# A change to a kernel

A Trainium2 kernel in raw Bass. Each change is traced through the code before it is run; then its result is given, and at the end why.

## The inputs

From the reference program:

~~~python
D_MODEL = 1024
BATCH = 1
SEQ = 256
DEPTH = 2
HEAD_DIM = 64
N_HEADS = D_MODEL // HEAD_DIM
N_KV_HEADS = 4
GROUP = N_HEADS // N_KV_HEADS
ROPE_THETA = 10000.0
RMS_EPS = 1e-6
NEG_INF = -1e30
POS_INF = 1e30
IDX_HEADS = 8
IDX_DIM = HEAD_DIM
DSA_TOPK = 256
DSA_Q_BLOCK = 128
CMP_LEN = 32
CMP_STRIDE = 16
CMP_HIDDEN = 256
SLC_LEN = 64
SLC_TOPN = 16
WINDOW = 512
NSA_Q_BLOCK = 64
N_NSA_BRANCH = 3
D_FF = 256 * ((8 * D_MODEL // 3 + 255) // 256)
N_EXPERTS = 8
TOP_K_EXPERTS = 2
D_FF_EXPERT = 7 * D_MODEL // 2
N_A_LAYERS = max(1, DEPTH // 2)
N_B_LAYERS = DEPTH - N_A_LAYERS
N_DENSE_LAYERS = (DEPTH + 1) // 2
N_MOE_LAYERS = DEPTH // 2
A_WIDTHS = (N_HEADS * HEAD_DIM, N_KV_HEADS * HEAD_DIM, N_KV_HEADS * HEAD_DIM, IDX_HEADS * IDX_DIM, IDX_DIM, IDX_HEADS)
A_IN = sum(A_WIDTHS)
B_IN = N_HEADS * HEAD_DIM + N_NSA_BRANCH * N_HEADS
KV_WIDTH = 2 * N_NSA_BRANCH * N_KV_HEADS * HEAD_DIM
F32 = jnp.float32
DEPTH_2 = 1
GRID_W = 64
CTX_LEN = 256
D_MIX = D_MODEL
def setup_inputs(seed=0):
    out = dict(first_inputs(seed))
    for name, value in second_inputs(seed + 1).items():
        if name != "x":
            out[name + "_2"] = value
    return out
def setup_inputs(seed=0):
    import zlib
    import numpy as np
    out = dict(_drawn_inputs(seed))
    spreads = {}
    factors = {'kv_gain': 3.488,
     'b_kv_ada': 8.0,
     'g_post_ffn_2': 4.748,
     'conv_b_2': 8.0,
     'mlstm_skip_2': 3.585,
     'b_router_group_2': 2.72,
     'b_router_expert_2': 8.0}
    for name, (base, spread) in spreads.items():
        noise = np.random.default_rng([zlib.crc32(name.encode()), seed]).standard_normal(out[name].shape)
        drawn = base * np.exp(spread * noise) if base else spread * noise
        out[name] = jnp.asarray(drawn.astype(out[name].dtype))
    for name, factor in factors.items():
        out[name] = (out[name] * factor).astype(out[name].dtype)
    return out
~~~

## The kernel

This version passes the check below. Parts that the changes do not touch are left out, as marked.

~~~python
import math
from contextlib import ExitStack
import numpy as np
import concourse.bass as bass
from concourse import mybir
F32 = mybir.dt.float32
I32 = mybir.dt.int32
ACT = mybir.ActivationFunctionType
ALU = mybir.AluOpType
AX = mybir.AxisListType.X
P = 128
D = 1024
KT = D // P
# ... lines 14 to 39 left out
PACK = [
# ... lines 41 to 43 left out
    ("before", P), ("iota", 96), ("part", 1),
    ("attn_gain", 2 * KT), ("ffn_gain", 2 * KT), ("kv_gain", KT), ("final_gain", KT),
    ("g_pre_mix", KT), ("g_post_mix", KT), ("g_pre_ffn", KT), ("g_post_ffn", KT),
    ("b_ada", 96), ("b_kv_ada", 16), ("b_ada_2", 48), ("c", KT), ("c2", KT * 2),
# ... lines 48 to 60 left out
def program(nc, A, out):
    with ExitStack() as ctx:
# ... lines 63 to 74 left out
        hT = sb("hT", [P, KT, T])
        uT = sb("uT", [P, KT, T])
# ... lines 77 to 88 left out
        psum = ctx.enter_context(nc.psum_tensor("psum", [P, 8, 512], F32))
        def pk(name, *dims):
            o, w = OFF[name]
            ap = pack[:, o:o + w]
            if dims:
                ap = ap.rearrange(f"p (a b) -> p a b", a=dims[0])
            return ap
        def ar(o, n):
            return arena[:, o:o + n]
# ... lines 98 to 140 left out
        act2 = uT.rearrange("p a n -> p (a n)").rearrange("p (a n) -> p a n", a=4)
# ... lines 142 to 161 left out
        class Mix:
            def __init__(self, tag, E, F, N, U, nslot, tab):
# ... lines 164 to 175 left out
                flat = uT.rearrange("p a n -> p (a n)")
# ... lines 177 to 184 left out
                return 2 if self.CH * self.U % 2 and c == 0 else 1
        mix = [Mix("m1", E1, F1, 96, 1, 7, posi[:, 0:64]), Mix("m2", E2, F2, 96, 1, 3, posi[:, 64:128])]
        by_token = sq.rearrange("p a n -> p (a n)").rearrange("p (t n) -> p t n", t=NT)
        res = sem("results")
        act_took = sem("act_took"); dve_took = sem("dve_took")
        vec = sem("vector_steps")
        consts = sem("consts_ready")
        s_cact = sem("c_activated")
        s_hT = sem("h_ready")
        s_ang = sem("angles_ready"); s_trig = sem("trig_ready")
        s_sq = sem("squares_ready"); s_norm = sem("normed"); s_part = sem("blocks_scaled")
        s_sqc = sem("context_squares"); s_normc = sem("context_normed")
        s_rope = sem("roped")
        s_relused = sem("relu_used")
        s_scored = sem("scored"); s_exp = sem("exponentials"); s_prob = sem("probs_normed")
        s_pv = sem("pv_done"); s_otook = sem("heads_taken")
        s_mod = sem("mods_ready")
        s_g = sem("gate_done"); s_u = sem("up_done"); s_sg = sem("silu_done")
        s_hid = sem("hidden_ready"); s_dn = sem("down_done"); s_y = sem("y_taken")
        s_xb = sem("windows_ready")
        s_top = sem("top_found"); s_e = sem("top_exponential"); s_lg = sem("gates_by_token")
        s_a = sem("choices_ready"); s_tab = sem("tables_ready")
        s_fin = sem("final_rows")
        s_ctxT = sem("context_ready"); s_pad = sem("pads_zero"); s_blk = sem("blocks_ready")
        s_conv = sem("convolved"); s_act2 = sem("conv_activated")
        s_soft = sem("log_sigmoid_in"); s_softd = sem("log_sigmoid_out"); s_rows = sem("gate_rows_in")
        s_decay = sem("context_decays"); s_lat = sem("latent_rows_ready"); s_kw = sem("keys_weighted")
        s_max = sem("row_maxima"); s_gcol = sem("gate_columns_in"); s_gcold = sem("gate_columns_out")
        s_pexp = sem("gate_exponentials"); s_sm = sem("gated_scores"); s_var = sem("variances")
        s_std = sem("deviations"); s_hn = sem("heads_normed"); s_m = sem("mlstm_ready"); s_p2 = sem("pack2_in")
        ones = onesk
        ident = pk("ident")
        stream, state = [], {"slot": 0}
        landed = [0] * NSLOT
        place, freed = {}, {}
        def add(name, src, a, b, rel=None, slot=None):
            if slot is None:
                slot = state["slot"]
                state["slot"] = (slot + 1) % NSLOT
            landed[slot] += 1
            place[name] = (slot, 16 * landed[slot], a, b)
            freed[name] = rel
            stream.append((name, src))
        def kcols(w, c0, c1):
# ... lines 229 to 239 stand in the diff
        for n in range(2):
            add_cols(f"wout.{n}", A["a_w_out"][0], 512 * n, 512 * n + 512)
        def add_ffn(tag, wg, wu, wd, F, half, behind):
            for c in range(-(-F // 512)):
                f0, f1 = 512 * c, min(512 * c + 512, F)
                end = half + -(-f1 // 256)
                add_cols(f"{tag}.g{c}", wg, f0, f1, rel=(s_g, end))
                add_cols(f"{tag}.u{c}", wu, f0, f1, rel=(s_u, end))
                for n, w, k in (behind[c] if c < len(behind) else ()):
                    add_cols(f"{n}.{k}", w, 512 * k, 512 * k + 512)
                add(f"{tag}.d{c}", wd[f0:f1, :].rearrange("(k p) n -> p k n", p=P), (f1 - f0) // P, D,
                    rel=(s_dn, end))
        add_ffn("ffn", A["ffn_w_gate"][0], A["ffn_w_up"][0], A["ffn_w_down"][0], D_FF, 0, batches)
        HALVES0 = D_FF // 256
        for n in range(3):
            add_cols(f"wkv.{n}", A["w_kv"], 512 * n, 512 * n + 512)
        for n, w in (("w1k", "cmp_w1_k"), ("w1v", "cmp_w1_v")):
            add(n, A[w].rearrange("(k p) n -> p k n", p=P), 16, 256)
        for n, (c0, c1) in enumerate(((0, 512), (512, 1024), (1024, 1072))):
            add_cols(f"wq.{n}", A["b_w_q"][0], c0, c1)
        for c in range(12):
            add_cols(f"ada2.{c}", A["w_ada_2"][0], 512 * c, 512 * c + 512)
        for n in range(2):
            add_cols(f"bout.{n}", A["b_w_out"][0], 512 * n, 512 * n + 512)
        BEFORE_MOE1 = len(stream)
        SLOT1 = state["slot"]
        for j in range(7):
            mix[0].slots.append((SLOT1 + j) % NSLOT if j < 6 else NSLOT)
        AFTER_MOE1 = len(stream)
        add("ctx2", A["ctx_2"][0].rearrange("(t p) n -> p t n", p=P), NT, D)
        for n in range(3):
            add_cols(f"win2.{n}", A["w_in_2"][0], 512 * n, 512 * n + 512)
        for n in range(2):
            add_cols(f"out2.{n}", A["w_out_2"][0], 512 * n, 512 * n + 512)
        mix[1].slots = [(state["slot"] + i) % NSLOT for i in range(3)]
        def slot_view(slot, a, b):
            v = ring[:, slot, :] if slot < NSLOT else slot7
            return v[:, 0:a * b].rearrange("p (a b) -> p a b", a=a)
        def tile_chunk(m, u, c, r):
            M = mix[m]
            if m == 0:
                n = 3 * c + r
                return M.slots[n % 7], n % 7, 3, n // 7 + 1
            return M.slots[3 * u + r], 3 * u + r, 1, 1
        for n, nm in enumerate([f"ada0.{c}" for c in range(12)] + [f"{n}.{c}" for n, _, c in ada_rest]):
            freed[nm] = (s_acc, n + 1)
        jobs = []
        taken = {"A": 0, "V": 0}
        took_sem = {"A": act_took, "V": dve_took}
        seen = {"A": 0, "V": 0}
        mark = {}
        def open_job(pe, label, who):
            n = len(jobs)
            if n >= len(RR):
                _, w, k = jobs[n - len(RR)]
                pe.wait_ge(took_sem[w], k)
            taken[who] += 1
            jobs.append((label, who, taken[who]))
            mark.setdefault(label, []).append((took_sem[who], taken[who]))
            return psum[:, RR[n % len(RR)], :], mark[label][-1]
        def next_job(eng, label, who):
            n = [i for i, j in enumerate(jobs) if j[1] == who][seen[who]]
            assert jobs[n][0] == label, (jobs[n], label)
            seen[who] += 1
            eng.wait_ge(res, n + 1)
            return psum[:, RR[n % len(RR)], :]
        def b3(ap, a):
            return ap.rearrange("p (a n) -> p a n", a=a)
        def bc(ap, a):
            return ap.rearrange("p (a n) -> p a n", a=1).to_broadcast([ap.shape[0], a, ap.shape[1]])
        ATT = {"dsa": 32, "nsa": 96}
        att_base = {"dsa": 0, "nsa": 32}
        def att_units(kind):
            if kind == "dsa":
                return [(h, t, 0, P * (t + 1)) for h in range(NH) for t in range(NT)]
            return [(h, t, b, NCMP if b == 0 else P * (t + 1)) for h in range(NH) for t in range(NT) for b in range(3)]
        cw = ar(3072, 1024).rearrange("p (i g n) -> p i g n", i=2, g=4)
        abv = ar(1024, 2048).rearrange("p (t c g n) -> p t c g n", t=2, c=2, g=4)
        M_SCALE = DH ** -0.5
        def srange(j, t):
            return (0, P * (t + 1)) if j < MH else (P * t, T)
        def mlstm_units():
            return [(j, t) for j in range(8) for t in range(NT)]
        def M(i):
            return mods[:, KT * i:KT * i + KT]
        def M2(i, which):
            return mods[:, 112:208].rearrange("p (a w) -> p a w", w=2)[:, KT * i:KT * i + KT, which]
# ... lines 327 to 333 stand in the diff
        @block.tensor
        def _(pe):
            def chunk(name):
                slot, val, a, b = place[name]
                pe.wait_ge(land[slot], val)
                return ring[:, slot, 0:a * b].rearrange("p (a b) -> p a b", a=a)
            def column_sums(n, acc, base):
                pe.wait_ge(s_acc, n)
                for j in range(4):
                    mm = pe.matmul(psum[:, 0, base + j:base + j + 1], acc[:, P * j:P * j + P], ones[:, 0:1],
                                   start=True, stop=True)
                mm.then_inc(s_sums, 1)
            def ada2_step(s):
                c, k = s // KT, s % KT
                if c < 12:
                    if k == 0:
                        ada2_step.w = chunk(f"ada2.{c}")
                        if c >= 2:
                            pe.wait_ge(s_rowc, c - 1)
                    r = HD * (c % 2)
                    mm = pe.matmul(psum[r:r + 2, 0, :], c2[:, k, :], ada2_step.w[:, k, :], start=(k == 0), stop=(k == KT - 1),
                                   skip_group_check=True)
                    if k == KT - 1:
                        mm.then_inc(s_row, 1)
                        freed[f"ada2.{c}"] = (s_row, c + 1)
                if s >= 10 and (s - 10) % KT == 0:
                    c = (s - 10) // KT
                    r = HD * (c % 2)
                    b, _ = open_job(pe, "acol", "V")
                    pe.wait_ge(s_rowc, c + 1)
                    for j in range(4):
                        mm = pe.transpose(b[:, 2 * j:2 * j + 2], tmp[r:r + 2, 0, P * j:P * j + P], ident[r:r + 2, r:r + 2])
                    mm.then_inc(res, 1)
            def norm():
                b, _ = open_job(pe, "ms", "A")
                norm.n += 1
                pe.wait_ge(s_sq, norm.n)
                for k in range(KT):
                    mm = pe.matmul(b[:, 0:T], ones[:], sq[:, k, :], start=(k == 0), stop=(k == KT - 1))
                mm.then_inc(res, 1)
            norm.n = 0
            def proj(label, who, wt, c0, nblk, X, rows=P, last=False, kt=KT):
                b, took = open_job(pe, label, who)
                for j in range(nblk):
                    for k in range(kt):
# ... lines 379 to 390 left out
            def frees(name):
                freed[name] = (res, len(jobs))
# ... lines 393 to 511 left out
            def routing(m, X):
# ... lines 513 to 522 left out
                pe.matmul(b[:, 0:E], pk("before"), a[:, 0, :], start=True, stop=True)
                pe.matmul(b[:, E:2 * E], pk("before"), a[:, 1, :], start=True, stop=False)
# ... lines 525 to 564 left out
                pe.wait_ge(*mark["byt"][-1])
                gather()
                last = pe.value_load(M.tab[0:1, TABLE:TABLE + 1], min_val=0, max_val=TABLE - 2)
                with pe.Fori(0, last + 1) as q:
                    for u in range(U):
                        for c in range(CH):
                            n = CH * u + c
                            w = chunk_of(q, u, c, 0)
                            if c == 0:
                                pe.wait_ge(M.xgA, q * U + (u + 1))
                                pe.wait_ge(M.xgV, q * U + (u + 1))
                            else:
                                pe.wait_ge(M.sg, q * (CH * U) + n)
                            for f in range(4):
                                for k in range(KT):
                                    mm = pe.matmul(psum[:, 0, N * f:N * f + N], w[:, k, P * f:P * f + P], M.xg[:, k, :],
                                                   start=(k == 0), stop=(k == KT - 1), skip_group_check=True)
                            mm.then_inc(M.g, 1)
                            w = chunk_of(q, u, c, 1)
                            if c > 0:
                                pe.wait_ge(M.hid, q * (CH * U) + (n + 2))
                            for f in range(4):
                                for k in range(KT):
                                    mm = pe.matmul(psum[:, 1, N * f:N * f + N], w[:, k, P * f:P * f + P], M.xg[:, k, :],
                                                   start=(k == 0), stop=(k == KT - 1), skip_group_check=True)
                            mm.then_inc(M.u, 1)
                            if c == 0:
                                pe.wait_ge(M.yA, q * U + (u + 1))
                                pe.wait_ge(M.yV, q * U + (u + 1))
                                pe.wait_ge(M.selg, q * U + (u + 1))
                                scatter()
                            else:
                                down(q, u, c - 1)
                            if c == CH - 1:
                                pe.wait_ge(M.sel, q * U + (u + 2))
                                pe.wait_ge(M.hid, q * (CH * U) + (n + 3))
                                gather()
                                down(q, u, c)
                done = last * U + (U + 1)
                pe.wait_ge(M.yA, done)
                pe.wait_ge(M.yV, done)
                pe.wait_ge(M.selg, done)
                scatter()
            pe.wait_ge(s_pack, 16)
            pe.wait_ge(consts, 1)
# ... lines 610 to 616 stand in the diff
            w = chunk("win.0")
            proj("raw", "A", w, 0, 2, uT)
            proj("raw", "A", w, 256, 2, uT)
            frees("win.0")
            rope_unit("pair", 0)
            w = chunk("win.1")
            proj("raw", "A", w, 0, 2, uT)
            rope_unit("pair", 1)
            proj("raw", "A", w, 256, 2, uT)
            frees("win.1")
            rope_unit("pair", 2)
            w = chunk("win.2")
            proj("raw", "A", w, 0, 2, uT)
            rope_unit("pair", 3)
            tokproj("v", "A", w, 256, 256, uT)
            frees("win.2")
            rope_unit("dup", 4)
            w = chunk("win.3")
            proj("raw", "A", w, 0, 2, uT)
            rope_unit("pair", 5)
            proj("raw", "A", w, 256, 2, uT)
            frees("win.3")
            rope_unit("pair", 6)
            w = chunk("win.4")
            proj("raw", "A", w, 0, 1, uT, rows=HD)
# ... lines 642 to 647 stand in the diff
                for h in range(IDX_H):
                    b, _ = open_job(pe, "I", "A")
                    r = (h % 2) * HD
                    pe.matmul(b[:, 0:L], iqT[r:r + HD, h // 2, P * t:P * t + P], ikd[r:r + HD, 0:L],
                              start=True, stop=True).then_inc(res, 1)
            pe.wait_ge(*mark["v"][0])
            attention("dsa", [lambda r, g, L: kd[r:r + HD, 0, g, 0:L]],
                      [lambda w, j, g: vt[0:w, 0, j, HD * g:HD * g + HD]])
            pe.wait_ge(s_otook, 8)
            for n in range(2):
# ... lines 658 to 669 stand in the diff
            norm()
            pe.wait_ge(s_norm, 3)
            w = chunk("wkv.0")
            proj("raw", "A", w, 0, 2, uk)
            proj("raw", "A", w, 256, 2, uk)
            frees("wkv.0")
            rope_unit("dup", 8)
            w = chunk("wkv.1")
            proj("raw", "A", w, 0, 2, uk)
            rope_unit("vdup", 9)
            tokproj("v", "A", w, 256, 256, uk)
            frees("wkv.1")
            rope_unit("dup", 10)
            w = chunk("wkv.2")
            proj("raw", "A", w, 0, 2, uk)
            tokproj("v", "A", w, 256, 256, uk)
            frees("wkv.2")
            rope_unit("dup", 11)
            for n, nm in enumerate(("w1k", "w1v")):
                w = chunk(nm)
                b, _ = open_job(pe, "w1", "A")
                pe.wait_ge(s_xb, n + 1)
                for cb in range(2):
                    for j in range(16):
                        mm = pe.matmul(b[:, 60 * cb:60 * cb + 60], w[:, j, P * cb:P * cb + P], xb[:, j, :, :],
                                       start=(j == 0), stop=(j == 15))
                mm.then_inc(res, 1)
                frees(nm)
            w2k, w2v = pk("w2k", 2), pk("w2v", 2)
            pe.wait_ge(*mark["w1"][1])
            b, _ = open_job(pe, "kc", "V")
            for cb in range(2):
                mm = pe.matmul(b[:, 0:60], w2k[:, cb, :], hid60[:, 0, cb, :], start=(cb == 0), stop=(cb == 1))
            mm.then_inc(res, 1)
            b, _ = open_job(pe, "vc", "V")
            for g in range(NKV):
                for cb in range(2):
                    mm = pe.matmul(b[0:NCMP, HD * g:HD * g + HD], hid60[:, 1, cb, NCMP * g:NCMP * g + NCMP],
                                   w2v[:, cb, :], start=(cb == 0), stop=(cb == 1))
            mm.then_inc(res, 1)
            w = chunk("wq.0")
            proj("raw", "A", w, 0, 2, uT)
            proj("raw", "A", w, 256, 2, uT)
            frees("wq.0")
            rope_unit("pair", 12)
            w = chunk("wq.1")
            proj("raw", "A", w, 0, 2, uT)
            rope_unit("pair", 13)
            proj("raw", "A", w, 256, 2, uT)
            frees("wq.1")
            rope_unit("pair", 14)
            w = chunk("wq.2")
            tokproj("gates", "A", w, 0, 48, uT)
            frees("wq.2")
# ... lines 724 to 733 left out
            for n in range(2):
# ... lines 735 to 737 left out
                frees(f"bout.{n}")
            norm()
            pe.wait_ge(s_norm, 4)
            router(uT, "router", E1)
            routing(0, uT)
# ... lines 743 to 753 left out
            frees("ctx2")
            norm()
# ... lines 756 to 760 left out
            norm()
# ... lines 762 to 764 left out
            for j in range(MH):
                b, _ = open_job(pe, "xm", "A")
                for sgm, X in enumerate((uT, ctxT)):
# ... lines 768 to 771 left out
            frees("win2.0")
            for n, label in ((1, "z"), (2, "uf")):
                w = chunk(f"win2.{n}")
                proj(label, "A", w, 0, 2, uT)
                proj(label, "A", w, 256, 2, uT)
                frees(f"win2.{n}")
# ... lines 778 to 895 left out
            for hp in range(2):
                b, _ = open_job(pe, "hT", "V")
# ... lines 898 to 903 left out
            for n in range(2):
                w = chunk(f"out2.{n}")
                for i in range(2):
                    b, _ = open_job(pe, "y", "A")
                    for jj in range(2):
                        for k in range(KT):
                            X = sq[:, k, :] if k < 4 else uf[:, k - 4, :]
# ... lines 911 to 913 left out
                frees(f"out2.{n}")
            norm()
            norm()
            pe.wait_ge(s_norm, 8)
            router(uT, "router2", 20)
            routing(1, uT)
# ... lines 920 to 923 left out
            norm()
            pe.wait_ge(s_hT, 8)
            for t in range(NT):
                for g in range(2):
                    b, _ = open_job(pe, "oT", "V")
                    for k in range(4):
                        mm = pe.transpose(b[:, P * k:P * k + P], hT[:, 4 * g + k, P * t:P * t + P], ident)
                    mm.then_inc(res, 1)
        @block.scalar
        def _(act):
# ... lines 934 to 936 left out
            def norm(X, ready):
                act.wait_ge(*ready)
                if norm.n:
                    act.wait_ge(s_norm, norm.n)
                norm.n += 1
                act.activation(sq[:], X[:], ACT.Square).then_inc(s_sq, 1)
                b = next_job(act, "ms", "A")
                act.activation(root[:], b[:, 0:T], ACT.Sqrt, bias=epsc[:, 0:1]).then_inc(act_took, 1)
            norm.n = 0
# ... lines 946 to 1030 left out
            norm(hT, (s_hT, 1))
            shift(uT, M(0), s_norm)
# ... lines 1033 to 1049 left out
            norm(hT, (s_hT, 2))
            shift(uT, M(3), s_norm)
            silu(0, HALVES0)
            norm(hT, (s_hT, 3))
            shift(uk, M(12))
            shift(uT, M(6), s_norm)
# ... lines 1056 to 1070 left out
            norm(hT, (s_hT, 4))
            shift(uT, M(9), s_norm)
# ... lines 1073 to 1078 left out
            norm(hT, (s_hT, 5))
# ... lines 1080 to 1083 left out
            norm(hT, (s_hT, 6))
            shift(ctxT, M2(0, 1), s_normc)
            shift(uT, M2(0, 0), s_norm)
# ... lines 1087 to 1146 left out
            norm(yT, mark["y"][3])
            norm(hT, (s_hT, 7))
            shift(uT, M2(3, 0), s_norm)
# ... lines 1150 to 1156 left out
            norm(yT, (s_y, 3))
        @block.vector
        def _(dve):
            count = {}
            def V(ins, s=None):
                s = s or vec
                count[s] = count.get(s, 0) + 1
                ins.then_inc(s, 1)
                dve.wait_ge(s, count[s])
            def N(ins, s):
                count[s] = count.get(s, 0) + 1
                ins.then_inc(s, 1)
            tt, ts, stt = dve.tensor_tensor, dve.tensor_scalar, dve.scalar_tensor_tensor
            def scaled(dst, X, g, r):
                for k in range(KT):
                    stt(dst[:, k, :], X[:, k, :], g[:, k:k + 1], r, ALU.mult, ALU.mult).then_inc(s_part, 1)
            def norm(n, X, outs):
                dve.wait_ge(*mark["ms"][n])
                V(dve.reciprocal(rstd[:], root[:]))
                for dst, g in outs:
                    scaled(dst, X, g, rstd[:])
                count[s_norm] = count.get(s_norm, 0) + 1
            def mods_from(n, chunks, src0, w, bias, rep):
                dve.wait_ge(s_sums, chunks)
                o = psum[:, 0, src0:src0 + w].rearrange("p (a b) -> p a b", b=rep)
                m = mods[:, src0:src0 + w].rearrange("p (a b) -> p a b", b=rep)
                V(stt(m, o, float(D), bias.rearrange("p (a b) -> p a b", b=1).to_broadcast([P, w // rep, rep]), ALU.mult, ALU.add), s_mod)
            def weigh(name, acc):
                slot, val, a, b = place[name]
                dve.wait_ge(land[slot], val)
                w = slot_view(slot, a, b)
                V(ts(acc, w[:, 0, :], cact[:, 0:1], None, ALU.mult))
                for k in range(1, KT):
                    V(stt(acc, w[:, k, :], cact[:, k:k + 1], acc, ALU.mult, ALU.add), s_acc if k == KT - 1 else None)
            def gain(dst, scale, g):
                V(stt(dst, scale, 1.0, g, ALU.add, ALU.mult))
            def G(i):
                return gsc[:, KT * i:KT * i + KT]
            def rope_pair(dst, src, src_ready, n=2):
                b = next_job(dve, "rot", "V")
                dve.wait_ge(*src_ready)
                V(tt(b3(tmp[:, 0], 2), b3(b, 2), bc(trig[:, 1, :], 2), ALU.mult), dve_took)
                V(tt(b3(tmp[:, 1], 2), src, bc(trig[:, 0, :], 2), ALU.mult))
                return tt(dst, b3(tmp[:, 0], 2), b3(tmp[:, 1], 2), ALU.add)
            def rope_dup(dst, names=("dup", "rotdup"), n=2):
                b = next_job(dve, names[0], "V")
                w = n * T
                V(tt(b3(tmp[:, 1, 0:w], n), b3(b[:, 0:w], n), bc(trig[:, 0, :], n), ALU.mult), dve_took)
# ... lines 1205 to 1212 stand in the diff
                          ALU.mult, ALU.add), dve_took)
                dve.sem_inc(s_hT, 1)
            def ada2_columns(c):
                b = next_job(dve, "acol", "V")
                m = mods[:, 112 + 8 * c:120 + 8 * c].rearrange("p (a b) -> p a b", b=2)
                bias = pk("b_ada_2")[:, 4 * c:4 * c + 4].rearrange("p (a b) -> p a b", b=1).to_broadcast([P, 4, 2])
                V(tt(m, b[:, 0:8].rearrange("p (a b) -> p a b", b=2), bias, ALU.add), dve_took)
            def attention(kind, masks, gate=None):
                units, base = att_units(kind), att_base[kind]
                for s in range(len(units) + 1):
                    if s < len(units):
                        h, t, br, L = units[s]
                        b = next_job(dve, "S", "V")
                        V(stt(score[:, s % 3, 0:L], b[:, 0:L], SCALE, masks[br][:, t, 0:L], ALU.mult, ALU.add), dve_took)
                        V(dve.tensor_reduce(nmx[:, s % 4:s % 4 + 1], score[:, s % 3, 0:L], AX, ALU.max, negate=True), s_scored)
                    if kind == "nsa" and s >= 10 and (s - 10) % KT == 0:
                        ada2_columns((s - 10) // KT)
                    if s >= 1:
                        u = s - 1
                        h, t, br, L = units[u]
                        dve.wait_ge(s_exp, base + u + 1)
                        r = rinv[:, u % 4:u % 4 + 1]
                        V(dve.reciprocal(r, rsum[:, u % 4:u % 4 + 1]))
                        if gate is not None:
                            V(tt(r, r, gate[:, t, 3 * h + br:3 * h + br + 1], ALU.mult))
                        p = prob[:, u % 3, 0:L]
                        if kind == "nsa" and br == 0:
                            V(stt(p, p, r, pk("cmp01", NT)[:, t, :], ALU.mult, ALU.mult), s_prob)
                        else:
                            V(ts(p, p, r, None, ALU.mult), s_prob)
            def ffn_static(half, n):
                for h in range(n):
                    dve.wait_ge(s_sg, half + h + 1)
                    dve.wait_ge(s_u, half + h + 1)
                    if half + h >= 2:
                        dve.wait_ge(s_dn, half + h - 1)
                    N(tt(hid[:, h % 2], sg[:, h % 2], b3(psum[:, 2 + h % 2, :], 2), ALU.mult), s_hid)
                    if h % 2 == 0 and h // 2 < len(batches):
                        for name, _, c in batches[h // 2]:
                            weigh(f"{name}.{c}", acc1(ffn_static.n))
                            ffn_static.n += 1
            ffn_static.n = 1
            def mixture(m):
                M = mix[m]
# ... lines 1257 to 1311 left out
            def add_sums(gate):
                for j in range(KT):
                    ins = stt(hT[:, j, :], psum[:, 4 + j // 2, T * (j % 2):T * (j % 2) + T], gate[:, j:j + 1], hT[:, j, :],
# ... lines 1315 to 1343 left out
                V(tt(p2, p1, small[:, 5:7, 0:1], ALU.mult))
                b = next_job(dve, "rank", "V")
                rkc = small[:, 7:10, 16:16 + E]
                V(ts(rkc, b[:, 0:3 * E].rearrange("p (a n) -> p a n", a=3), float(D), None, ALU.mult), dve_took)
                cnt, tiles, incl, base = rkc[:, 2, :], small[:, 4, 0:E], small[:, 4, 16:16 + E], small[:, 4, 32:32 + E]
                one = small[:, 6, 0:E]
                V(ts(tiles, cnt, float(N), 1.0, ALU.is_gt, ALU.add))
                for j in range(2, M.tiles_max):
                    V(stt(tiles, cnt, float(N * j), tiles, ALU.is_gt, ALU.add))
                V(dve.memset(one, 1.0))
                V(dve.tensor_tensor_scan(incl, one, tiles, 0.0, ALU.mult, ALU.add))
                V(tt(base, incl, tiles, ALU.subtract))
                V(ts(base, base, float(N), None, ALU.mult))
                V(tt(rkc[:, 0:2, :], rkc[:, 0:2, :], bc(base, NT), ALU.add))
                for i, oh in enumerate((oh1, oh2)):
                    V(tt(w, rkc[:, 0:2, :], oh, ALU.mult))
                    V(dve.tensor_reduce(cols3(54 + 2 * i), w, AX, ALU.add), s_lg if i else None)
                table, less, iota = small[:, 5, 16:48], small[:, 6, 16:48], pk("iota")[:, 0:TABLE]
                V(ts(table, iota, incl[:, 0:1], None, ALU.is_ge))
                for e in range(1, E):
                    V(stt(table, iota, incl[:, e:e + 1], table, ALU.is_ge, ALU.add))
                V(ts(table, table, float(E - 1), None, ALU.min))
                V(ts(less, iota, float(M.U), incl[:, E - 1:E], ALU.mult, ALU.is_lt))
                V(dve.tensor_reduce(cols[:, 59:60], less, AX, ALU.add))
                V(ts(cols[:, 59:60], cols[:, 59:60], -1.0, None, ALU.add))
                V(dve.tensor_copy(M.tab[:, 0:TABLE], table))
                V(dve.tensor_copy(M.tab[:, TABLE:TABLE + 1], cols[:, 59:60]), s_tab)
            def windows(n, src, pe_cols):
                v = src.rearrange("p g (m r) -> p r g m", r=16)
                for half in range(2):
                    for hb in range(2):
                        p0 = HD * half
                        dst = xb[p0:p0 + HD, 8 * hb:8 * hb + 8, :, :]
                        ins = []
                        for j in range(8):
                            ins = ts(dst[:, j], v[p0:p0 + HD, 2 * j + half, :, hb:hb + NCMP],
                                     pe_cols[p0:p0 + HD, 8 * hb + j:8 * hb + j + 1], None, ALU.add)
                V(ins, s_xb)
            V(dve.memset(onesk[:], 1.0 / D))
            V(dve.memset(zeros[:], 0.0))
            V(dve.memset(epsc[:], EPS), consts)
            dve.wait_ge(s_pack, 16)
            for t in range(NT):
                for g in range(2):
                    b = next_job(dve, "xT", "V")
# ... lines 1389 to 1399 stand in the diff
            V(ts(ang[:, 2, :], ang[:, 2, :], pk("inv"), None, ALU.mult))
            two_pi = 2 * math.pi
            C1 = 6.28125
            C2 = float(np.float32(np.float32((two_pi - C1) * 2 ** 20).astype(np.int32).astype(np.float64) / 2 ** 20))
            C3 = two_pi - C1 - C2
            for i, (turn, lift) in enumerate(((0.25, math.pi / 2), (0.0, 0.0))):
                a, k = ang[:, i, :], ang[:, 3, :]
                V(ts(k, ang[:, 2, :], 1 / two_pi, turn, ALU.mult, ALU.add))
                V(ts(k, k, 12582912.0, 12582912.0, ALU.add, ALU.subtract))
                V(stt(a, k, -C1, ang[:, 2, :], ALU.mult, ALU.add))
                V(stt(a, k, -C2, a, ALU.mult, ALU.add))
                V(stt(a, k, -C3, a, ALU.mult, ALU.add))
                V(ts(a, a, lift, 3.1415925, ALU.add, ALU.min))
                V(ts(a, a, -3.1415925, None, ALU.max))
            dve.sem_inc(s_ang, 1)
# ... lines 1415 to 1422 stand in the diff
            V(ts(iw[:], b[:, 0:16].rearrange("p (t n) -> p t n", t=2), IDX_H ** -0.5 * HD ** -0.5, None, ALU.mult), dve_took)
            V(rope_dup(b3(ikd, 1), ("dup0", "rotdup0"), 1), s_rope)
            causal = pk("causal", NT)
            for t in range(NT):
                L = P * (t + 1)
                for h in range(IDX_H):
                    i = IDX_H * t + h
                    dve.wait_ge(*mark["I"][i])
                    w = iw[:, t, h:h + 1]
                    if h == 0:
                        V(ts(acc8[:, 0:L], rel[:, i % 2, 0:L], w, None, ALU.mult), s_relused)
                    else:
                        V(stt(acc8[:, 0:L], rel[:, i % 2, 0:L], w, acc8[:, 0:L], ALU.mult, ALU.add), s_relused)
                V(tt(work[:, 0:L], acc8[:, 0:L], causal[:, t, 0:L], ALU.add))
                for _ in range(TOPK // 8):
                    V(dve.max(top8[:], work[:, 0:L]))
                    V(dve.match_replace(work[:, 0:L], top8[:], work[:, 0:L], TAKEN))
# ... lines 1440 to 1450 stand in the diff
            gain(G(2), M(13), pk("kv_gain"))
            gain(G(3), M(7), pk("attn_gain")[:, KT:2 * KT])
            gain(G(4), M(10), pk("ffn_gain")[:, KT:2 * KT])
            norm(2, hT, [(uk, G(2)), (uT, G(3))])
            V(rope_dup(kd[:, 0, 0:2, :]))
            V(rope_dup(kd[:, 0, 2:4, :]), s_rope)
            for i in range(2):
                b = next_job(dve, "dup", "V")
                V(dve.tensor_copy(vcd[:, 512 * i:512 * i + 512], b), dve_took)
            dve.sem_inc(s_rope, 1)
            count[s_rope] += 1
            V(rope_dup(kd[:, 1, 0:2, :]))
            V(rope_dup(kd[:, 1, 2:4, :]), s_rope)
            V(rope_dup(kd[:, 2, 0:2, :]))
            V(rope_dup(kd[:, 2, 2:4, :]), s_rope)
            windows(0, kd[:, 0], pk("pe_k"))
            dve.wait_ge(*mark["w1"][0])
            windows(1, vcd.rearrange("p (g n) -> p g n", g=4), pk("pe_v"))
            b = next_job(dve, "kc", "V")
            V(dve.tensor_copy(kcT, b3(b[:, 0:60], 4)), dve_took)
            b = next_job(dve, "vc", "V")
            V(dve.tensor_copy(vc[0:NCMP], b3(b[0:NCMP, 0:256], 4)), dve_took)
            for i in range(4):
                V(rope_pair(qT[:, 2 * i:2 * i + 2, :], raw[:, i % 2], mark["raw"][12 + i]), s_rope)
            dve.wait_ge(*mark["gates"][0])
            attention("nsa", [pk("cmpneg", NT), causal, causal], gates)
            ada2_columns(11)
            residual(M(8))
            norm(3, hT, [(uT, G(4))])
            gain(G(5), M2(1, 0), pk("g_pre_mix"))
            gain(G(6), M2(1, 1), pk("g_pre_mix"))
            V(tt(G(7), M2(2, 0), pk("g_post_mix"), ALU.mult))
            gain(G(8), M2(4, 0), pk("g_pre_ffn"))
            V(tt(G(9), M2(5, 0), pk("g_post_ffn"), ALU.mult))
            b = next_job(dve, "router", "V")
            lg = small[:, 0:2, 32:32 + E1]
            V(dve.tensor_copy(lg, b[:, 0:2 * E1].rearrange("p (t n) -> p t n", t=2)), dve_took)
            top2(0, lg)
            mixture(0)
            add_sums(M(11))
            for t in range(NT):
                for g in range(2):
                    b = next_job(dve, "xT", "V")
                    V(dve.tensor_copy(ctxT[:, 4 * g:4 * g + 4, P * t:P * t + P], b3(b, 4)), dve_took)
# ... lines 1495 to 1497 left out
            for k in range(KT):
                ins = stt(uT[:, k, :], hT[:, k, :], pk("final_gain")[:, k:k + 1], rstd[:], ALU.mult, ALU.mult)
# ... lines 1500 to 1502 left out
            V(tt(hT[:], uT[:], sincos[:], ALU.add), s_hT)
            dve.wait_ge(*mark["msc"][0])
            V(dve.reciprocal(rstd_c, root_c))
            scaled(ctxT, ctxT, G(6), rstd_c)
            norm(5, hT, [(uT, G(5))])
# ... lines 1508 to 1622 left out
            for hp in range(2):
                b = next_job(dve, "hT", "V")
# ... lines 1625 to 1631 left out
            def norm_residual(n, X, g):
# ... lines 1633 to 1635 left out
                for k in range(KT):
                    ins = stt(hT[:, k, :], xn[:, k, :], g[:, k:k + 1], hT[:, k, :], ALU.mult, ALU.add)
                V(ins, s_norm)
                dve.sem_inc(s_hT, 1)
            norm_residual(6, yT, G(7))
            norm(7, hT, [(uT, G(8))])
# ... lines 1642 to 1661 left out
            norm_residual(8, yT, G(9))
# ... lines 1663 to 1732 left out
def constants():
# ... lines 1734 to 1757 left out
    C["before"] = (np.arange(P)[:, None] < np.arange(P)[None, :]) / D
# ... lines 1759 to 1776 left out
BIG = ["w_ada", "w_kv_ada", "w_ada_2", "a_w_in", "a_w_out", "ffn_w_gate", "ffn_w_up", "ffn_w_down", "w_kv",
       "cmp_w1_k", "cmp_w1_v", "b_w_q", "b_w_out", "moe_w_gate", "moe_w_up", "moe_w_down", "w_in_2", "w_out_2",
       "w_gate_2", "w_up_2", "w_down_2", "x", "positions", "ctx_2"]
def kernel(**inputs):
# ... lines 1781 to 1788 left out
    for n in ("attn_gain", "ffn_gain", "kv_gain", "final_gain", "b_ada", "b_kv_ada", "b_ada_2"):
# ... lines 1790 to 1820 left out
    A = {n: nc.dram_tensor(f"in_{n}", a.shape, mybir.dt.from_np(a.dtype), kind="ExternalInput").ap()
         for n, a in arrays.items()}
# ... lines 1823 to 1826 left out
~~~

## The check

Each version is built for the chip and then run in the instruction-level simulator with its race detector on. The run must end, and the outputs must be finite and agree with the reference within bounds. A version can fail by a data race, a semaphore race, a deadlock, NaN or inf, wrong values, a read of memory that it has not written, or a refusal by the build. The simulator fills memory that was never written with NaN and refuses most reads of bytes that still belong to an earlier tile.

## Change 1, to the kernel above

~~~diff
--- before.py
+++ after.py
@@ -229,11 +229,14 @@
             return w.rearrange("(k p) n -> p k n", p=P)[:, :, c0:c1]
         def add_cols(name, w, c0, c1, **kw):
             add(name, kcols(w, c0, c1), w.shape[0] // P, c1 - c0, **kw)
-        for c in range(12):
+        FIRST = 4
+        for c in range(FIRST):
             add_cols(f"ada0.{c}", A["w_ada"][0], 512 * c, 512 * c + 512)
         w_in = A["a_w_in"][0]
         for n, (c0, c1) in enumerate(((0, 512), (512, 1024), (1024, 1536), (1536, 2048), (2048, 2120))):
             add_cols(f"win.{n}", w_in, c0, c1)
+        for c in range(FIRST, 12):
+            add_cols(f"ada0.{c}", A["w_ada"][0], 512 * c, 512 * c + 512)
         ada_rest = [("ada1", A["w_ada"][1], c) for c in range(12)] + [("kvada", A["w_kv_ada"], c) for c in range(4)]
         batches = [ada_rest[i:i + 3] for i in range(1, 16, 3)]
         add_cols("ada1.0", A["w_ada"][1], 0, 512)
@@ -327,7 +330,7 @@
         ctx_sq = ar(6160, 2048).rearrange("p (k n) -> p k n", k=KT)
         root_c, rstd_c = trig[:, 0, :], trig[:, 1, :]
         def acc0(c):
-            return ar(4096 + 512 * c, 512)
+            return ar(4096 + 512 * c if c < FIRST else 8192 + 512 * (c - FIRST) if c < 7 else 10240 + 512 * (c - 7), 512)
         def acc1(n):
             return ar(512 * n, 512)
         block = ctx.enter_context(nc.Block())
@@ -610,7 +613,7 @@
             transposes_in(uk_rows, s_x, 16)
             pe.wait_ge(s_cact, 1)
             c2 = cact[:, KT:3 * KT].rearrange("p (k a) -> p k a", a=2)
-            for c in range(12):
+            for c in range(FIRST):
                 column_sums(c + 1, acc0(c), 4 * c)
             norm()
             pe.wait_ge(s_norm, 1)
@@ -642,6 +645,8 @@
             tokproj("iw", "V", w, 64, 8, uT)
             frees("win.4")
             rope_unit("one", 7)
+            for c in range(FIRST, 7):
+                column_sums(c + 1, acc0(c), 4 * c)
             pe.wait_ge(s_rope, 8)
             for t in range(NT):
                 L = P * (t + 1)
@@ -658,12 +663,19 @@
                 w = chunk(f"wout.{n}")
                 for i in range(2):
                     proj("mix", "V", w, 256 * i, 2, oT)
-                frees(f"wout.{n}")
+                    if i == 1:
+                        frees(f"wout.{n}")
+                    if 2 * n + i:
+                        c = 6 + 2 * n + i
+                        column_sums(c + 1, acc0(c), 4 * c)
             norm()
             settle()
             pe.wait_ge(s_norm, 2)
             ffn(static_names("ffn", 6), 0, HALVES0, uT)
             pe.wait_ge(s_sg, HALVES0)
+            for c in (10, 11):
+                column_sums(c + 1, acc0(c), 4 * c)
+            pe.wait_ge(s_mod, 4)
             for n in range(16):
                 column_sums(13 + n, acc1(n), 48 + 4 * n)
             pe.wait_ge(s_y, 1)
@@ -1205,8 +1217,10 @@
                 b = next_job(dve, names[1], "V")
                 V(tt(b3(tmp[:, 0, 0:w], n), b3(b[:, 0:w], n), bc(trig[:, 1, :], n), ALU.mult), dve_took)
                 return tt(dst, b3(tmp[:, 0, 0:w], n), b3(tmp[:, 1, 0:w], n), ALU.add)
-            def residual(gate):
+            def residual(gate, before=None):
                 for i in range(4):
+                    if before:
+                        before(i)
                     b = next_job(dve, "mix", "V")
                     V(stt(hT[:, 2 * i, :], b[:, 0:T], gate[:, 2 * i:2 * i + 1], hT[:, 2 * i, :], ALU.mult, ALU.add))
                     V(stt(hT[:, 2 * i + 1, :], b[:, T:2 * T], gate[:, 2 * i + 1:2 * i + 2], hT[:, 2 * i + 1, :],
@@ -1389,11 +1403,10 @@
                     V(dve.tensor_copy(hT[:, 4 * g:4 * g + 4, P * t:P * t + P], b3(b, 4)), dve_took)
             dve.sem_inc(s_hT, 1)
             dve.wait_ge(s_cact, 1)
-            for c in range(12):
+            for c in range(FIRST):
                 weigh(f"ada0.{c}", acc0(c))
-            mods_from(0, 12, 0, 48, pk("b_ada")[:, 0:48], 1)
+            mods_from(0, FIRST, 0, 16, pk("b_ada")[:, 0:16], 1)
             gain(G(0), M(1), pk("attn_gain")[:, 0:KT])
-            gain(G(1), M(4), pk("ffn_gain")[:, 0:KT])
             norm(0, hT, [(uT, G(0))])
             dve.wait_ge(s_pos, 16)
             V(dve.tensor_copy(ang[:, 2, :], posi[:]))
@@ -1415,8 +1428,11 @@
             dve.wait_ge(s_trig, 1)
             for i in range(4):
                 V(rope_pair(qT[:, 2 * i:2 * i + 2, :], raw[:, i % 2], mark["raw"][i]), s_rope)
+                if i % 2:
+                    weigh(f"ada0.{4 + i // 2}", acc0(4 + i // 2))
             V(rope_dup(kd[:, 0, 0:2, :]))
             V(rope_dup(kd[:, 0, 2:4, :]), s_rope)
+            weigh("ada0.6", acc0(6))
             V(rope_pair(iqT[:, 0:2, :], raw[:, 1], mark["raw"][5]), s_rope)
             V(rope_pair(iqT[:, 2:4, :], raw[:, 0], mark["raw"][6]), s_rope)
             b = next_job(dve, "iw", "V")
@@ -1440,11 +1456,16 @@
                 V(ts(work[:, 0:L], work[:, 0:L], TAKEN, NEG, ALU.is_gt, ALU.mult))
                 V(tt(selm[:, t, 0:L], work[:, 0:L], causal[:, t, 0:L], ALU.add))
             attention("dsa", [selm])
+            mods_from(0, 7, 16, 8, pk("b_ada")[:, 16:24], 1)
+            residual(M(2), lambda i: weigh(f"ada0.{7 + i}", acc0(7 + i)))
+            mods_from(0, 10, 24, 16, pk("b_ada")[:, 24:40], 1)
+            gain(G(1), M(4), pk("ffn_gain")[:, 0:KT])
+            norm(1, hT, [(uT, G(1))])
+            weigh("ada0.11", acc0(11))
             weigh("ada1.0", acc1(0))
-            residual(M(2))
-            norm(1, hT, [(uT, G(1))])
             ffn_static(0, HALVES0)
             dve.wait_ge(s_dn, HALVES0)
+            mods_from(1, 12, 40, 8, pk("b_ada")[:, 40:48], 1)
             add_sums(M(5))
             mods_from(1, 28, 48, 48, pk("b_ada")[:, 48:96], 1)
             mods_from(2, 28, 96, 16, pk("b_kv_ada"), 1)
~~~

### Trace

1. Hunks in order.
- Stream: `ada0.0..3` come first, then `win.0..4`, then `ada0.4..11`, then `ada1.0`. This touches ring slots, `land` and `freed`.
- `acc0(c)`: arena words 4096+512c for c<4, 8192+512(c-4) for c=4..6, 10240+512(c-7) for c=7..11.
- PE start: `column_sums` only for c=0..3 (PSUM bank 0 columns 0..15, `s_acc`, `s_sums`).
- PE after `rope_unit("one", 7)`: `column_sums` for c=4..6.
- PE `wout` loop: `column_sums` for c=7..9 between `mix` jobs; after `ffn`, c=10, 11, then `wait_ge(s_mod, 4)`.
- DVE `residual` gains a `before(i)` hook.
- DVE start: four `weigh`, `mods_from` over 16 columns, `gain(G(1))` removed.
- DVE rope: `weigh` of `ada0.4`, `.5`, `.6` (`s_acc` 5..7).
- DVE after attention: three new `mods_from`, `weigh` of `ada0.7..11`, `gain(G(1))` moved, `weigh("ada1.0")` moved after `norm(1)`.

2. Does `s_acc` keep its numbering? DVE order is 0..3 (1..4), `.4` at i=1 (5), `.5` at i=3 (6), `.6` (7), `7+i` for i=0..3 (8..11), `.11` (12), `ada1.0` (13). This matches `freed[nm] = (s_acc, n + 1)` and `column_sums(c + 1, ...)`. `s_sums` counts in PE order: 4, then 7, then c=7, 8, 9 at 2n+i = 1, 2, 3 give 10, then 12, then 28. The waits 4, 7, 10, 12, 28 agree.

3. Ring slots. `j < 6 else NSLOT` in the first mixture points to NSLOT = 6; its definition is left out. With 6: `ada0.0..3` take 0..3, `win.0..4` take 4, 5, 0, 1, 2, `ada0.4..11` take 3, 4, 5, 0, 1, 2, 3, 4, `ada1.0` 5, `wout.0` 0, `wout.1` 1, `ffn.g0` 2, `ffn.u0` 3. A load into a slot needs the previous tenant freed; the issuing loop is left out, but `freed` and `landed` serve that purpose.

4. Early loads. `win.2..4` and `ada0.4` need `s_acc` 1..4, which DVE gives at the start. `ada0.5` needs `win.0` freed, `ada0.6` needs `win.1` freed. DVE reaches `weigh("ada0.5")` after `rope_pair` i=3 and `weigh("ada0.6")` after the `dup` pair; PE has passed `frees("win.1")` before `rope_unit("pair", 2)`. PE's `column_sums(5..7)` sit after `rope_unit("one", 7)`, and DVE gives `s_acc` 7 before the `iqT` ropes. No cycle forms here.

5. The `wout` loads. `ada0.7` (slot 0) follows `win.2` and `ada0.8` (slot 1) follows `win.3`; both land early. `wout.0` takes slot 0 after `ada0.7`, so it needs `freed["ada0.7"] = (s_acc, 8)`. `wout.1` takes slot 1 after `ada0.8` and needs `s_acc` 9. In stream order `ada1.0` stands before `wout.0` and needs slot 5 from `ada0.6` (`s_acc` 7, met); `ada0.10` and `ada0.11` need `s_acc` 5 and 6, met.

6. Can DVE give 8 and 9 without the `mix` jobs? In `residual`, `before(0)` runs before `next_job(dve, "mix", "V")`, so `weigh("ada0.7")` gives 8 with no dependence on `wout.0`. Then `wout.0` loads, PE makes `mix` job 0, DVE takes it, `before(1)` gives 9, and `wout.1` can load. PE after job 1 waits on `s_acc` 8, met. After job 2 it waits on 9, after job 3 on 10 (`before(2)`, which needs only job 1). `before(3)` gives 11 after job 2. The chain advances to the end. Even with a different NSLOT of 7, `wout.0` would follow an `ada0` chunk seven places back, `ada0.6`, which is earlier still.

7. FFN loads. `ffn.g0` (slot 2) needs `ada0.9` freed, 10; `ffn.u0` (slot 3) needs 11; the batch `ada1.1..3` takes 4, 5, 0 and needs 12, 13 and `frees("wout.0")`; `ffn.d0` takes slot 1. DVE gives 12 and 13 after `norm(1)`, which needs only PE's `norm()`. `frees` at i == 1 is called with the same `len(jobs)` as before, since `column_sums` opens no job. Nothing blocks.

8. `mods_from(0, 7, 16, 8)` reads bank 0 columns 16..23 (chunks 4, 5), which is `M(2)`. These are written by `column_sums` c=4, 5 before the `I` jobs and attention. Does attention overwrite bank 0? `RR` and the attention body are left out. `ada2_step` uses `psum[.., 0, :]` during the `nsa` attention, which fits bank 0 being outside the rotation and outside the attention accumulators. The `dsa` survival of columns 16..27 is not shown directly.

9. Bank 0 ordering around that read. The next PE write is `column_sums` c=7, which waits on `s_acc` 8; DVE gives 8 after `mods_from` completed, because `V` waits on `s_mod`. The earlier read of columns 0..15 precedes `s_acc` 5 the same way. `mods_from(0, 10, 24, 16)` reads 24..39 after `s_sums` 10; chunk 6 (24..27) keeps its data, since the Trainium skill page "PSUM — Partial Sum Buffer" states that a first matmul clears written-bits over the bank, not data. Each column matmul has `start=True, stop=True`, so none accumulates.

10. After that read, the next writer of bank 0 may be `ffn`: the gate banks are left out, while `ffn_static` reads up from banks 2 and 3, which suggests gates in 0 and 1. PE waits on `s_norm` 2 first, which ACT's `shift(uT, M(3), s_norm)` gives after DVE's `scaled`, itself after the `mods_from`. That also orders ACT's read of `M(3)` if `shift` waits on `s_part`; its body is left out. `column_sums` c=10, 11 come after `wait_ge(s_sg, HALVES0)`, so ACT has finished with the gate banks.

11. `s_mod`: increments are columns 0..15 (1), 16..23 (2), 24..39 (3), 40..47 (4). PE's `wait_ge(s_mod, 4)` holds the sixteen sums into columns 48..111 until DVE read 40..47. DVE waits on `s_dn` HALVES0 and `s_sums` 12, both given by PE earlier, so no cycle. `M(5)` is ready before `add_sums(M(5))`. `V` waits on each count, so each value has one increment. Left-out waits on `s_mod` with old values 2 or 3 would now pass earlier; the printed shifts of `M(12)` and `M(6)` follow `(s_hT, 3)`, and whether they rely on `s_mod` is not printed.

12. Arena. `acc0(4..6)` covers 8192..9727, written during rope; `acc0(7..11)` covers 10240..12799, written after attention, with `acc0(10)` (11776..12287) and `acc0(11)` (12288..12799) live through the whole FFN. The old range ended at 10240, so the new top is 2560 words higher. `acc1(0..15)` covers 0..8191 and does not overlap `acc0(4..11)`. The arena size and the places of `raw`, `qT`, `oT`, `sg`, `hid`, `yT` are left out, so overlap and bounds cannot be formed from the printed lines. All `acc0` reads follow their `weigh` by `s_acc`. Operands are of the same kind as before.

13. Weighing. Semaphore counts agree, the ring chain through `wout.0` is closed by `before(i)` standing ahead of `next_job`, and each bank 0 write is ordered after the DVE read. The riskiest printed access is `column_sums` c=7 into bank 0 against `mods_from(0, 7, 16, 8)`, closed by `pe.wait_ge(s_acc, n)` with n = 8. The arena placement remains unverified, with a data race the likeliest fault if it overlaps. On the printed lines the forecast is a pass.

Verdict before the run: it passes the check (chance of passing: 62 in 100).

### Result

The version passed the check. It also gave the right result on a Trainium2 chip.

## Why change 1 passed

A near version failed with a data race:

~~~text
PsumBankConflict: PSUM bank conflict (core 0): DVE READ(psum) and the earlier PE WRITE(psum) both use PSUM bank 0, partitions 0-31, and nothing orders them: the earlier instruction is PE instruction #994 and engine DVE is only synchronized with PE instructions through #984.
Prior Instruction I-1313 :  PE Matmult out=[dt.float32@psum_set+57:[[4096, 128], [1, 1]]] in=[dt.float32@onesk_set:[[128, 128], [1, 1]], dt.float32@arena_set+1152:[[13632, 128], [1, 128]]] start_tensor_calc=True stop_tensor_calc=True tile_size=(128, 128) tile_position=(0, 0) 
[cut]
~~~

From that version to this one:

~~~diff
--- before.py
+++ after.py
@@ -676,4 +676,5 @@
             for c in (10, 11):
                 column_sums(c + 1, acc0(c), 4 * c)
+            pe.wait_ge(s_mod, 4)
             for n in range(16):
                 column_sums(13 + n, acc1(n), 48 + 4 * n)
@@ -1456,5 +1457,5 @@
                 V(tt(selm[:, t, 0:L], work[:, 0:L], causal[:, t, 0:L], ALU.add))
             attention("dsa", [selm])
-            mods_from(0, 6, 16, 8, pk("b_ada")[:, 16:24], 1)
+            mods_from(0, 7, 16, 8, pk("b_ada")[:, 16:24], 1)
             residual(M(2), lambda i: weigh(f"ada0.{7 + i}", acc0(7 + i)))
             mods_from(0, 10, 24, 16, pk("b_ada")[:, 24:40], 1)
~~~

The change adds `mods_from(1, 12, 40, 8, ...)`, a DVE read of bank 0 columns 40..47. It waits only for `s_sums` 12, while PE still has sixteen `column_sums(13 + n, acc1(n), 48 + 4 * n)` to write into columns 48..111 of that bank. Their `s_acc` waits, 13..28, do not hold PE back, because DVE gives those counts before the read. `pe.wait_ge(s_mod, 4)` does: that read is the fourth `s_mod` increment (columns 0..15, 16..23, 24..39, 40..47). Before the change, the two bank 0 reads at this point both waited for `s_sums` 28, after all these writes.

The near version lacks that wait. Its other difference, `s_sums` 6 instead of 7 for the read of columns 16..23, concerns the c=6 writes into columns 24..27, not the write the message names. Its message names a PE write at `psum_set+57` from `arena_set+1152`: column 48+8+1 and word 1024+128, so n=2, j=1. That is the tenth matmul after the c=11 sums, and #994 lies ten past #984. The DVE instruction is not printed; the read of 40..47 is the only printed DVE read of bank 0 between the waits for `s_sums` 12 and 28.

The rule comes from the message and from the Trainium skill page "PSUM — Partial Sum Buffer": two engines must be kept apart per bank and quadrant, even on disjoint columns. The near version on a chip: not run.

The trace in hindsight. The forecast was right. Step 11 decided it, tying `wait_ge(s_mod, 4)` to the read of 40..47. Step 13 ranked c=7 as riskiest; the near run failed at the pair of step 11.

Step 7 is false in "needs only PE's `norm()`": DVE waits on `mark["ms"][1]`, an `act_took` count that ACT's Sqrt gives.

Steps 3 to 7 rested on a guessed NSLOT of 6 and the left-out issuing loop; steps 8 to 12 on left-out `RR`, attention, `ffn`, `shift` and arena layout. The pass settles these doubts for this version. The message's arena row of 13632 words, likely the same here, holds the top word 12799.

To carry over. When one PSUM read is split into earlier partial reads of a bank that PE goes on filling, check for each read that PE's next write to that bank waits on a count given after the read. Disjoint columns do not keep the two engines apart, and a wait on a count given earlier orders nothing.
